# A change to a kernel

A Trainium2 kernel in raw Bass. Each change is traced through the code before it is run; then its result is given, and at the end why.

## The inputs

From the reference program:

~~~python
D_MODEL = 1024
BATCH = 1
SEQ = 512
DEPTH = 1
D_POOL = D_MODEL // 2
POOL_WINDOWS = (2, 4, 8, 16)
POOL_GROUP = D_POOL // len(POOL_WINDOWS)
D_GLA_V = D_MODEL // 2
GLA_HEADS = 4
GLA_DK = (D_GLA_V // 2) // GLA_HEADS
GLA_DV = D_GLA_V // GLA_HEADS
GLA_RANK = 16
GATE_NORM = 16.0
GLA_CHUNK = 64
D_IN = D_POOL + 2 * GLA_HEADS * GLA_DK + 2 * D_GLA_V + 2 * GLA_RANK
N_EXPERTS = 32
N_GROUPS = 4
EXPERTS_PER_GROUP = N_EXPERTS // N_GROUPS
TOP_K = 2
D_FF = 512
MOE_BLOCK = 512
EPS = 1e-6
kernel_name = "hybrid_pool_gla_groupmoe_adaln_encoder"
_drawn_inputs = setup_inputs
def setup_inputs(seed: int = 0) -> dict:
    key = jax.random.key(seed)
    ks = jax.random.split(key, 20)
    f32 = jnp.float32
    nrm = lambda k, shape, scale: jax.random.normal(k, shape, f32) * scale
    L, D = DEPTH, D_MODEL
    return {
        "x": nrm(ks[0], (BATCH, SEQ, D), 1.0),
        "c": nrm(ks[1], (BATCH, D), 1.0),
        "w_mod": nrm(ks[2], (L, D, 6 * D), 0.5 * D ** -0.5),
        "b_mod": nrm(ks[3], (L, 6 * D), 0.02),
        "w_in": nrm(ks[4], (L, D, D_IN), D ** -0.5),
        "w_pool": nrm(ks[5], (L, len(POOL_WINDOWS), POOL_GROUP, POOL_GROUP), POOL_GROUP ** -0.5),
        "pool_scale": 1.0 + nrm(ks[6], (L, D_POOL), 0.02),
        "w_gk_up": nrm(ks[7], (L, 2, GLA_RANK, GLA_HEADS * GLA_DK), GLA_RANK ** -0.5),
        "b_gk": nrm(ks[8], (L, 2, GLA_HEADS * GLA_DK), 0.1),
        "gla_norm_g": 1.0 + nrm(ks[9], (L, GLA_DV), 0.02),
        "w_out": nrm(ks[10], (L, D, D), D ** -0.5),
        "w_router": nrm(ks[11], (D, N_EXPERTS), D ** -0.5),
        "b_router": nrm(ks[12], (N_EXPERTS,), 0.01),
        "w1": nrm(ks[13], (L, N_EXPERTS, D, D_FF), D ** -0.5),
        "w3": nrm(ks[14], (L, N_EXPERTS, D, D_FF), D ** -0.5),
        "w2": nrm(ks[15], (L, N_EXPERTS, D_FF, D), D_FF ** -0.5),
        "final_g": 1.0 + nrm(ks[16], (D,), 0.02),
    }
def setup_inputs(seed=0):
    import zlib
    import numpy as np
    out = dict(_drawn_inputs(seed))
    spreads = {}
    factors = {'pool_scale': 5.452, 'b_gk': 4.255, 'gla_norm_g': 4.331, 'final_g': 2.869}
    for name, (base, spread) in spreads.items():
        noise = np.random.default_rng([zlib.crc32(name.encode()), seed]).standard_normal(out[name].shape)
        drawn = base * np.exp(spread * noise) if base else spread * noise
        out[name] = __import__('jax').numpy.asarray(drawn.astype(out[name].dtype))
    for name, factor in factors.items():
        out[name] = (out[name] * factor).astype(out[name].dtype)
    return out
~~~

## The kernel

This version passes the check below. Parts that the changes do not touch are left out, as marked.

~~~python
from contextlib import ExitStack
import numpy as np
import concourse.bass as bass
from concourse import mybir
F32 = mybir.dt.float32
F32R = mybir.dt.float32r
BF16 = mybir.dt.bfloat16
I32 = mybir.dt.int32
ALU = mybir.AluOpType
ACT = mybir.ActivationFunctionType
AX_X = mybir.AxisListType.X
P = 128
D = 1024
S = 512
KD = D // P
NT = S // P
# ... lines 17 to 23 left out
E_N, G_N, EPG = 32, 4, 8
# ... lines 25 to 27 left out
CAP = 64
PAIRS = E_N // 2
ROUNDS = S // CAP
UNIT = 4096
SLOTS = 8
PRE_SLOTS = 4
UPP = 6
XPAIR = 3
XUNITS = 3
XTRA = S * 2 // CAP
HALVES_FIRST = (0, 2, 4, 6, 1, 3, 5, 7)
AHEAD = 2
BUFS = 4
SC = dict(c=(0, 8), bmod=(8, 24), pscale=(24, 28), bgk=(28, 32), ng=(32, 33), eps=(33, 34))
SC_N = 34
CP = dict(ident=(0, 128), iota=(128, 192), off=(192, 200), tok=(200, 204), quarter=(204, 205))
# ... lines 44 to 83 left out
JOBS = ([f"xT{k}" for k in range(4)] + ["mr0", "xT4", "xT5", "mr2", "xT6", "mcol0", "xT7", "mr1", "mr3", "mcol1"]
# ... lines 85 to 94 left out
JOB = {n: i for i, n in enumerate(JOBS)}
# ... lines 96 to 106 left out
OUT_SCALAR = (["mr0", "mr2", "mr1", "mr3"]
# ... lines 108 to 120 left out
def build(nc, A, out, g2_row, x1_row):
    ctx = ExitStack()
    with ctx:
# ... lines 124 to 129 left out
        def place(name, at, shape, dt=F32):
            n = 1
            for d_ in shape[1:]:
                n *= d_
            assert at + n <= total or dt == BF16
            return nc.alloc_sbuf_tensor_at(name, shape, dt, offset=first + 4 * at)
        assert first + 4 * total <= nc.sbuf_usable_end
        X1, BIG, MID, LOW = (SLOTS * UNIT + i * UNIT for i in range(4))
        YA = SLOTS * UNIT + 4 * UNIT
# ... lines 139 to 149 left out
        w_hi = place("w_hi", 4 * UNIT, [P, DEPTH, 512], F32R)
        w_lo = place("w_lo", 4 * UNIT + DEPTH * 512, [P, DEPTH, 512], F32R)
        wo_hi = place("wo_hi", 4 * UNIT, [P, KD, 512], F32R)
        wo_lo = [place(f"wo_lo{hf}", STREAM[f"wo{hf}"] * UNIT, [P, KD, 512], F32R) for hf in range(2)]
        wr_hi = place("wr_hi", LOW, [P, KD, P], F32R)
        wr_lo = place("wr_lo", LOW + KD * P, [P, KD, P], F32R)
        spread = place("spread", YA, [P, 3 * D])
        g1b, sc2b, sh2b = (spread[:, i * D:(i + 1) * D] for i in range(3))
# ... lines 158 to 167 stand in the diff
        blocks, blocks_to, one32 = (lists[:, 256 + i * 32:288 + i * 32] for i in range(3))
        before_j = lists[:, 384:896].rearrange("p (j e) -> p j e", j=XTRA)
        list_e, list_r = lists[:, 896:912], lists[:, 912:928]
        xg_rows = place("xg_rows", BIG, [P, D])
        slot_tok = place("slot_tok", BIG + D, [P, BUFS, S], F32R)
        g2b = place("g2b", BIG + 3 * D, [P, D])
        onehot_t = place("onehot", LOW, [P, NT, P], F32R)
        after = place("after", 4 * UNIT, [P, 2 * UNIT])
# ... lines 176 to 179 left out
        def take(n):
            at[0] += n
            assert at[0] <= 965
            return keep[:, at[0] - n:at[0]]
        cp = take(CP_N)
        ident, iota, offs, tok, quarter = (cp[:, a:b] for a, b in CP.values())
        cols = take(SC_N)
        col = {n: cols[:, a:b] for n, (a, b) in SC.items()}
        wrt = take(KD * E_N).rearrange("p (k e) -> p k e", k=KD)
        iota32 = take(E_N)
# ... lines 190 to 197 stand in the diff
        modc = take(16)
        cs = take(KD)
        ssq = take(NT)
        table_in = take(1)
        rstd = take(NT)
        b_rt = take(E_N)
        rank_pair = take(NT * 2).rearrange("p (t e) -> p t e", t=NT)
        decay = take(4 * NCH).rearrange("p (a c) -> p a c", a=4)
# ... lines 206 to 247 left out
        h2 = mid[:, :].rearrange("p (t n) -> p t n", t=NT)
# ... lines 249 to 255 left out
        onehot = onehot_t[:, :, :].bitcast(F32)
        xg = low[:, 512:2560].rearrange("p (b k s) -> p b k s", b=2, k=KD)
# ... lines 258 to 260 left out
        bank = [ctx.enter_context(nc.psum_tensor(f"bank{i}", [P, 512], F32)) for i in range(8)]
        def sems(names):
            return [sem(n) for n in names.split()]
        landed = [sem(f"landed{i}") for i in range(SLOTS)] + [sem("landed_middle")]
        x_in = [sem(f"x_in{t}") for t in range(NT)]
        cols_in, ident_in, keep_in, tmp_in, small_in, wr_in, bias_rows_in, bias_in, g2bias_in, mod_summed = sems(
            "cols_in ident_in keep_in tmp_in small_in wr_in bias_rows_in bias_in g2bias_in mod_summed")
        job_done, out_scalar, out_vector = sems("job_done out_scalar out_vector")
        vector_chain, pool_chain = sems("vector_chain pool_chain")
        cs_ready, cb_ready, ssq_ready, std_ready, xn_ready = sems("cs_ready cb_ready ssq_ready std_ready xn_ready")
        h_mixed, h_parts, wr_parts, w_hi_ready, w_lo_ready, chunk_used = sems("h_mixed h_parts wr_parts w_hi_ready w_lo_ready chunk_used")
        cat_hi_ready, cat_lo_ready, h2_saved = sems("cat_hi_ready cat_lo_ready h2_saved")
        pads_zero, pooled, neg_abs, gate_exp, softplus, b_ready = sems("pads_zero pooled neg_abs gate_exp softplus b_ready")
        exp_ready, qe_ready, kd_ready, att_zero = sems("exp_ready qe_ready kd_ready att_zero")
        ss_done, ss_root, rst_ready, cat_ready, mix_scaled, h2_scaled, h2_ready, lgt_done, lgt_out, chosen = sems(
            "ss_done ss_root rst_ready cat_ready mix_scaled h2_scaled h2_ready lgt_done lgt_out chosen")
        g2_saved, g2_in, rows_zero, moe_init = sems("g2_saved g2_in rows_zero moe_init")
        rank_cols, p_ready, gath, turned, xg_ready, pt_psum, pt_ready, w_ready = sems(
            "rank_cols onehot_ready gathered turned xg_ready pt_psum pt_ready w_ready")
        a_done, sil_ready, hid_ready, t_done, hidt_ready = sems(
# ... lines 281 to 290 stand in the diff
        w_mod, w_in, w_out = A["w_mod"][0], A["w_in"][0], A["w_out"][0]
        def rows(w):
            return w.rearrange("(k p) n -> p k n", p=P)
        def unit(slot, k):
            if slot == MIDDLE:
                return mid.rearrange("p (k n) -> p k n", k=k)
            return ring[:, slot, :].rearrange("p (k n) -> p k n", k=k)
# ... lines 298 to 306 left out
        UNITS, XUNIT = [], []
        for p_ in range(PAIRS):
            UNITS += [(p_, k_) for k_ in range(UPP)]
            if p_ == XPAIR:
                XUNIT = list(range(len(UNITS), len(UNITS) + XUNITS))
# ... lines 312 to 319 left out
        def landed_at(n):
            slot = n % SLOTS
            return 16 * (PRE_USES[slot] + len([m for m in range(slot, n + 1, SLOTS) if UNITS[m][0] is not None]))
        def full(eng, name):
            eng.wait_ge(job_done, JOB[name] + 1)
            return bank[JOB[name] % 8]
        def read_out(eng, name):
            if name in OUT_SCALAR:
# ... lines 328 to 341 stand in the diff
            elif name in SUMMED:
                eng.wait_ge(mod_summed, KD * (SUMMED.index(name) + 1))
            elif name in SPLIT:
                count = KD * (SPLIT.index(name) + 1)
                eng.wait_ge(w_hi_ready, count)
                eng.wait_ge(w_lo_ready, count)
            else:
                eng.wait_ge(job_done, JOB["mr" + name[1:]] + 1)
        @block.sync
        def _(sp):
# ... lines 352 to 355 left out
            for name, slot in STREAM.items():
                if arrival(name) > 1:
                    used_up(sp, [n for n in NAMES if STREAM[n] == slot][arrival(name) - 2])
                elif slot == MIDDLE:
                    sp.wait_ge(job_done, JOB["xT7"] + 1)
                sp.dma_start(unit(slot, KD), pre_source(name)).then_inc(landed[slot], 16)
            def expert_unit(n):
# ... lines 363 to 366 left out
                sp.dma_start(unit(slot, kk), w[:, e, :, :]).then_inc(landed[slot], 16)
            sp.wait_ge(g2_saved, 16)
            for n in (0, 3, 2, 1, 4, 5, 6, 7):
                if n < PRE_SLOTS:
                    used_up(sp, [m for m in NAMES if STREAM[m] == n][-1])
                elif n == PRE_SLOTS:
                    sp.wait_ge(job_done, JOB["wo13"] + 1)
                    sp.dma_start(g2b[:, :], g2_row.to_broadcast([P, D])).then_inc(g2_in, 16)
                expert_unit(n)
            sp.wait_ge(moe_init, 1)
            sp.wait_ge(listed, 1)
            blocks_ahead = sp.value_load(extra_n[0:1, 1:2], min_val=AHEAD, max_val=XTRA + AHEAD)
            def slot_used_up(n):
                p, k = UNITS[n]
                if p is None:
                    sp.wait_ge(x_down if k == 2 else x_up, blocks_ahead)
# ... lines 383 to 386 left out
            def extra_units(j):
                e = sp.value_load(extra_e[0:1, bass.ds(j, 1)], min_val=0, max_val=E_N - 1)
                if not isinstance(j, int):
                    sp.wait_ge(x_down, j + AHEAD)
                for n, w, kk in zip(XUNIT, (w1_r, w3_r, w2_r), (KD, KD, KF)):
                    src = w[:, bass.ds(e, 1), :, :].rearrange("p e k n -> p (e k) n")
                    sp.dma_start(unit(n % SLOTS, kk), src).then_inc(x_weights, 16)
# ... lines 394 to 400 left out
            sp.dma_start(tail_fg, A["final_g"].rearrange("(a n) -> a n", a=1).to_broadcast([P, D])).then_inc(tail_in, 16)
# ... lines 402 to 406 left out
        def h2_tile(eng, t):
            eng.wait_ge(h2_ready, t + 1)
# ... lines 409 to 411 left out
        def _(pe):
            mm = nc.tensor.matmul
# ... lines 414 to 598 left out
            def norms_spread():
                pe.wait_ge(rst_ready, 1)
                for h in range(HEADS):
                    b = norm_banks[h]
                    r_ = slice(32 * h, 32 * h + 32)
                    mm(b[:, :], sel[r_, :], rst[r_, :], start=True, stop=True, tile_position=(32 * h, 0)).then_inc(job_done, 1)
# ... lines 605 to 615 left out
            def second_half(t):
# ... lines 617 to 624 left out
                last.then_inc(job_done, 1)
# ... lines 626 to 638 left out
            def h2_transposed(t):
                h2_tile(pe, t)
                for hf in range(2):
# ... lines 642 to 645 left out
                    last.then_inc(job_done, 1)
# ... lines 647 to 663 left out
            logits(3).then_inc(job_done, 1)
# ... lines 665 to 670 left out
            last.then_inc(job_done, 1)
            b = start("cnt")
            for u in range(NT):
                last = mm(b[:, 0:E_N], ones_b, chosen_b[:, u, :], start=u == 0, stop=u == NT - 1)
            last.then_inc(job_done, 1)
            pe.wait_ge(out_vector, len(OUT_VECTOR))
            pe.wait_ge(out_scalar, len(OUT_SCALAR))
# ... lines 678 to 690 stand in the diff
                    last = nc.tensor.transpose(TB[:, k * P:(k + 1) * P], by_k[:, k, :], ident)
                return last
            def slots_to_partitions():
                for e in range(2):
                    for t in range(NT):
                        mm(A1[e * CAP:(e + 1) * CAP, 0:2], onehot[:, t, e * CAP:(e + 1) * CAP],
                           pair_cols[:, t, e, :], start=t == 0, stop=t == NT - 1)
                for t in range(NT):
                    last = nc.tensor.transpose(CA[:, t * P:(t + 1) * P], onehot[:, t, :], ident)
                return last
            def up_product(n0, xb, w):
                bk = (A1, A3)[w]
# ... lines 703 to 708 left out
            def down_half(n0, hf):
                bk = (Y0, Y1)[hf]
                for k in range(KF):
                    for e in range(2):
                        n = n0 + 4 + e
                        last = mm(bk[e * CAP:(e + 1) * CAP, :], hid_t[:, k, e * CAP:(e + 1) * CAP],
                                  unit(n % SLOTS, KF)[:, k, hf * 512:(hf + 1) * 512],
                                  start=k == 0, stop=k == KF - 1)
                return last
            def combine_group(g, buf, hi, lo, bk):
                t, hf = g // 2, g % 2
# ... lines 720 to 744 stand in the diff
                    for hf in range(2):
                        last = mm(Y0[hf * CAP:(hf + 1) * CAP, :], hid_t[:, k, 0:CAP],
# ... lines 747 to 760 stand in the diff
            pe.wait_ge(p_ready, 2)
            pe.wait_ge(pt_ready, 1)
# ... lines 763 to 768 stand in the diff
                to_come = PAIRS - 1 - p
                nxt = min(to_come, 2)
                def weights(k):
                    for e in range(2):
                        n = n0 + 2 * k + e
                        pe.wait_ge(landed[n % SLOTS], landed_at(n))
                def combine(groups):
                    for g in groups:
                        if g >= 4:
                            pe.wait_ge(acc_done, 8 * p - 8 + (g - 3))
                        combine_group(g, (p - 1) % BUFS, y_hi, y_lo, SUM_BANKS[g % 4]).then_inc(c_done, 1)
                pe.wait_ge(xg_ready, 2 * p + 2)
                pe.wait_ge(w_ready, p + 1 + min(to_come, 1))
                if before:
# ... lines 783 to 788 stand in the diff
                    pe.wait_ge(hidt_ready, p)
                    combine(range(4))
                    pe.wait_ge(hid_ready, p)
                weights(1)
                up_product(n0, xg[:, p % 2], 1).then_inc(a_done, 1)
# ... lines 794 to 798 left out
                if nxt > 1:
# ... lines 800 to 802 left out
                    else:
                        pe.wait_ge(pt_ready, 2)
                    pe.wait_ge(sil_ready, p + 1)
# ... lines 806 to 829 stand in the diff
                turn_hid().then_inc(x_t, 1)
                pe.wait_ge(x_ht, j + 1)
# ... lines 832 to 845 stand in the diff
                if i % 4 == 0:
                    pe.wait_ge(yl_ready, 2 * PAIRS - 1 + i // 4)
                combine_group(g, (PAIRS - 1) % BUFS, y_hi, y_lo, EXTRA_BANKS[i]).then_inc(c_done, 1)
        def part_free(eng, c):
            if c >= DEPTH:
                u, k = divmod(c - DEPTH, KD)
                if k < KD - 1:
                    eng.wait_ge(chunk_used, (KD - 1) * u + k + 1)
                else:
                    eng.wait_ge(job_done, JOB[LAST_JOB[u]] + 1)
        def wo_part_free(eng, c):
            hf, k = divmod(c - 4 * KD, KD)
            if hf == 0:
                eng.wait_ge(job_done, JOB["g3"] + 1)
            elif k < KD - 1:
                eng.wait_ge(chunk_used, (KD - 1) * 4 + k + 1)
            else:
                eng.wait_ge(job_done, JOB["wo03"] + 1)
# ... lines 864 to 867 left out
        def _(act):
# ... lines 869 to 872 left out
            for t in range(NT):
# ... lines 874 to 876 left out
                a(rstd[:, t:t + 1], ssq[:, t:t + 1], ACT.Sqrt, bias=col["eps"], scale=1.0 / D).then_inc(std_ready, 1)
            def mod_copy(i):
                b = full(act, f"mr{i}")
                nc.scalar.copy(modr[:, i * 512:(i + 1) * 512], b[:, :]).then_inc(out_scalar, 1)
            def high_parts(c0, c1):
                for c in range(c0, c1):
# ... lines 883 to 885 left out
                    if SPLIT[c // KD][0] == "w":
                        wo_part_free(act, c)
                        nc.scalar.copy(wo_hi[:, c % KD, :], raw_chunk(c)).then_inc(w_hi_ready, 1)
                    else:
                        part_free(act, c)
                        nc.scalar.copy(w_hi[:, c % DEPTH, :], raw_chunk(c)).then_inc(w_hi_ready, 1)
# ... lines 892 to 966 left out
            for i in range(4):
# ... lines 968 to 970 left out
                nc.scalar.copy(kdtok[:, i // 2, i % 2, :, :].rearrange("p t c -> p (t c)"), b[:, :]).then_inc(out_scalar, 1)
            mod_part(10)
            mod_part(11)
            def high_cat(k):
                nc.scalar.copy(cat_hi[k // 4][:, k % 4, :], cat[:, k, :]).then_inc(cat_hi_ready, 1)
            read_out(act, "yp3")
            act.wait_ge(job_done, JOB["upd111"] + 1)
            for k in range(4):
                high_cat(k)
            act.wait_ge(job_done, JOB["mb11"] + 1)
            act.wait_ge(g2_saved, 16)
            high_parts(32, 36)
            for h in range(HEADS):
                b = full(act, f"o{h}")
                a(cat[:, 4 + h, :], b[:, :], ACT.Copy, scale=col["ng"])
                a(sq[:, h, :], b[:, :], ACT.Square).then_inc(out_scalar, 1)
# ... lines 987 to 993 left out
            def row_norm(t):
# ... lines 995 to 998 left out
                else:
                    a(h2[:, t, :], x1[:, t, :], ACT.Square, accum_out=ssq[:, t:t + 1]).then_inc(ssq_ready, 1)
                act.wait_ge(ssq_ready, NT + t + 1)
                a(rstd[:, t:t + 1], ssq[:, t:t + 1], ACT.Sqrt, bias=col["eps"], scale=1.0 / D).then_inc(std_ready, 1)
            def partial_sums(t):
                act.wait_ge(lgt_done, t + 1)
                c = slice(t * P, (t + 1) * P)
                nc.scalar.copy(logits_t[:, c], partial_bank(t)[:, 0:P]).then_inc(lgt_out, 1)
            def rows_turned(t):
                h2_tile(act, t)
                act.dma_start(x1_row[t * P:(t + 1) * P, :], h2[:, t, :]).then_inc(h2_saved, 16)
                for hf in range(2):
                    b = full(act, f"hT{t}{hf}")
                    dst = h2t[:, 4 * hf:4 * hf + 4, t * P:(t + 1) * P]
                    nc.scalar.copy(dst, b[:, :].rearrange("p (k t) -> p k t", k=4)).then_inc(out_scalar, 1)
# ... lines 1014 to 1027 left out
            a(rt_s.rearrange("p t e -> p (t e)"), b[:, 0:NT * E_N], ACT.Sigmoid).then_inc(out_scalar, 1)
            A1, A3, TB, Y0, Y1, G0, G1, CA = bank
            def take_turned(buf, hf):
                return nc.scalar.copy(xg[:, buf, 4 * hf:4 * hf + 4, :].rearrange("p k s -> p (k s)"), (G0, G1)[hf][:, :])
            def take_slots(q, buf):
                act.wait_ge(pt_psum, q + 1)
                nc.scalar.copy(slot_tok[:, buf, :], CA[:, :]).then_inc(pt_ready, 1)
            def turned_rows(q, buf):
                for hf in range(2):
                    act.wait_ge(turned, 2 * q + hf + 1)
                    take_turned(buf, hf).then_inc(xg_ready, 1)
            act.wait_ge(moe_init, 1)
# ... lines 1040 to 1045 stand in the diff
                if p > 0:
                    act.wait_ge(hid_ready, p)
                a(sil, A1[:, :], ACT.Silu).then_inc(sil_ready, 1)
                act.wait_ge(t_done, p + 1)
                nc.scalar.copy(hid_t.rearrange("p k s -> p (k s)"), TB[:, :]).then_inc(hidt_ready, 1)
                if to_come > 1:
# ... lines 1052 to 1070 stand in the diff
                nc.scalar.copy(hid_t.rearrange("p k s -> p (k s)"), TB[:, :]).then_inc(x_ht, 1)
                act.wait_ge(x_yf, j + 1)
                nc.scalar.copy(extra_y_hi[:, :], extra_y_raw[:, :]).then_inc(x_yh, 1)
            act.wait_ge(listed, 1)
# ... lines 1075 to 1081 stand in the diff
                act.wait_ge(acc_done, 8 * (PAIRS - 1) + HALVES_FIRST.index(2 * t + 1) + 1)
                a(h2[:, t, :], acc[:, t, :], ACT.Square, accum_out=ssq[:, t:t + 1]).then_inc(fin_ssq, 1)
                act.wait_ge(fin_ssq, t + 1)
                a(rstd[:, t:t + 1], ssq[:, t:t + 1], ACT.Sqrt, bias=col["eps"], scale=1.0 / D).then_inc(fin_std, 1)
        @block.vector
        def _(dve):
            v = nc.vector
            n_chain = [0]
            def link(ins):
                n_chain[0] += 1
                ins.then_inc(vector_chain, 1)
                dve.wait_ge(vector_chain, n_chain[0])
            dve.wait_ge(cs_ready, 1)
            v.tensor_copy(cb, cs.unsqueeze(2).to_broadcast([P, KD, 32])).then_inc(cb_ready, 1)
# ... lines 1096 to 1104 left out
            def mod_cols(half):
# ... lines 1106 to 1108 left out
                v.scalar_tensor_tensor(modc[:, sc], b[:, sc], 1.0, col["bmod"][:, sc], ALU.add, ALU.add).then_inc(out_vector, 1)
# ... lines 1110 to 1139 left out
            def mod_steps(n0, n1):
                for n in range(n0, n1):
# ... lines 1142 to 1148 left out
                    v.scalar_tensor_tensor(mod_sum[i], unit(slot, KD)[:, k, :], cs[:, k:k + 1], mod_sum[i],
                                           ALU.mult, ALU.add).then_inc(mod_summed, 1)
# ... lines 1151 to 1164 left out
            for i in range(4):
# ... lines 1166 to 1168 left out
                if i // 2 == 0:
                    ins = v.tensor_tensor_scan(t, reset, y, 0.0, ALU.mult, ALU.add)
                else:
                    ins = v.tensor_tensor_scan(t[:, ::-1], reset, y[:, ::-1], 0.0, ALU.mult, ALU.add)
# ... lines 1173 to 1188 left out
            def mod_row(i):
# ... lines 1190 to 1192 left out
                if i < 8:
                    ins = v.tensor_copy(dst[:, c], b[:, :])
                elif i < 10:
                    ins = v.scalar_tensor_tensor(dst[:, c], b[:, :], 1.0, dst[:, c], ALU.add, ALU.add)
                else:
                    ins = v.tensor_tensor(dst[:, c], b[0:1, :], g2bias[:, c], ALU.add)
# ... lines 1199 to 1221 left out
            for d in range(2):
                for pr in range(2):
                    full(dve, f"upd{d}{pr}0")
                    full(dve, f"upd{d}{pr}1")
                    def upd(n):
                        bk = bank[JOB[f"upd{d}{pr}{n % 2}"] % 8]
                        return bk[:, (n // 2) * P:(n // 2 + 1) * P]
                    order = list(range(NCH - 1)) if d == 0 else list(range(NCH - 1, 0, -1))
                    for i, n in enumerate(order):
                        s_out = st[d][:, pr, n if d == 0 else n - 1, :]
                        if i == 0:
                            ins = v.tensor_copy(s_out, upd(n))
                        else:
                            s_in = st[d][:, pr, n - 1 if d == 0 else n, :]
                            ins = v.scalar_tensor_tensor(s_out, s_in, decay[:, 2 * d + pr, n:n + 1], upd(n), ALU.mult, ALU.add)
                        if i < NCH - 2:
                            link(ins)
                        else:
                            ins.then_inc(out_vector, 2)
# ... lines 1241 to 1264 left out
            def residual(hf, t):
# ... lines 1266 to 1269 left out
                return v.tensor_tensor(x1[:, t, c], x1[:, t, c], b[:, :], ALU.add).then_inc(out_vector, 1)
            for t in range(NT):
                residual(0, t)
            def normed(t):
# ... lines 1274 to 1278 left out
                v.tensor_tensor(h2[:, t, :], h2[:, t, :], sh2b, ALU.add).then_inc(h2_ready, 1)
# ... lines 1280 to 1283 left out
            residual(1, 2)
            residual(1, 3)
            normed(2)
# ... lines 1287 to 1292 stand in the diff
            gview = lambda z: z.rearrange("p t (g e) -> p t g e", g=G_N)
            big4 = [P, NT, G_N, EPG]
            iota_g = iota32[:, 0:G_N].unsqueeze(1).to_broadcast([P, NT, G_N])
            iota_e = iota32[:, 0:EPG].unsqueeze(1).to_broadcast([P, NT, EPG])
            link(v.tensor_tensor(rt_sel, rt_s, b_rt.unsqueeze(1).to_broadcast([P, NT, E_N]), ALU.add))
            for t in range(NT):
                for g in range(G_N):
                    ins = v.max(rt_srt[:, t, g, :], rt_sel[:, t, g * EPG:(g + 1) * EPG])
# ... lines 1301 to 1326 left out
            v.tensor_copy(pair_cols[:, :, :, 1], tok.unsqueeze(2).to_broadcast([P, NT, 2]))
            b = full(dve, "rk")
            v.scalar_tensor_tensor(rankm[:, :, 0:E_N], b[:, 0:NT * E_N].rearrange("p (t e) -> p t e", t=NT), 1.0, rt_a,
                                   ALU.add, ALU.mult).then_inc(out_vector, 1)
            b = full(dve, "cnt")
            v.tensor_copy(held, b[:, 0:E_N]).then_inc(out_vector, 1)
            dve.wait_ge(out_vector, len(OUT_VECTOR))
# ... lines 1334 to 1339 stand in the diff
                v.tensor_copy(pair_cols[:, :, :, 0], weights)
                dve.wait_ge(cols_ready, cols_count)
                return v.tensor_tensor(onehot_t[:, :, :].rearrange("p t (e s) -> p (t e) s", e=2),
                                       rank_pair.rearrange("p t e -> p (t e)").unsqueeze(2).to_broadcast([P, NT * 2, CAP]),
                                       iota8, ALU.is_equal)
# ... lines 1345 to 1354 stand in the diff
            def low_part(lo, raw, hi, hf):
                c = slice(hf * 512, (hf + 1) * 512)
                return v.tensor_tensor(lo[:, c], raw[:, c], hi[:, c].bitcast(F32), ALU.subtract)
            def add_group(g, bk):
                t, hf = g // 2, g % 2
                c = slice(hf * 512, (hf + 1) * 512)
                return v.tensor_tensor(acc[:, t, c], acc[:, t, c], bk[:, :], ALU.add)
            def add_up(p, groups):
                for g in groups:
                    dve.wait_ge(c_done, 8 * p - 8 + (g + 1))
                    add_group(g, SUM_BANKS[g % 4]).then_inc(acc_done, 1)
            dve.wait_ge(job_done, len(JOBS))
            dve.wait_ge(out_scalar, len(OUT_SCALAR))
# ... lines 1368 to 1372 left out
            def then(ins):
                n_lists[0] += 1
                ins.then_inc(lists_chain, 1)
                dve.wait_ge(lists_chain, n_lists[0])
# ... lines 1377 to 1383 left out
            then(v.tensor_tensor_scan(blocks_to, one32, blocks, 0.0, ALU.mult, ALU.add))
            then(v.tensor_tensor(before_j, blocks_to.unsqueeze(1).to_broadcast([P, XTRA, E_N]), j_by_e, ALU.is_lt))
            then(v.tensor_reduce(list_e, before_j, AX_X, ALU.add))
            v.tensor_scalar(extra_e, list_e, float(E_N - 1), None, ALU.min)
            then(v.tensor_tensor(before_j, before_j, blocks.unsqueeze(1).to_broadcast([P, XTRA, E_N]), ALU.mult))
            then(v.tensor_reduce(list_r, before_j, AX_X, ALU.add))
            then(v.tensor_tensor(list_r, j_plus_1, list_r, ALU.subtract))
            v.tensor_scalar(extra_r, list_r, float(ROUNDS - 1), None, ALU.min)
# ... lines 1392 to 1397 stand in the diff
                    dve.wait_ge(pt_psum, p + 2)
                    one_hot_pair(p + 2)
                if p > 0:
                    add_up(p, range(4))
                dve.wait_ge(a_done, 2 * p + 2)
                dve.wait_ge(sil_ready, p + 1)
                v.tensor_tensor(hid, sil, A3[:, :], ALU.mult).then_inc(hid_ready, 1)
                if p > 0:
# ... lines 1406 to 1423 stand in the diff
                for hf in range(2):
                    r_ = slice(hf * CAP, (hf + 1) * CAP)
                    ins = v.scalar_tensor_tensor(extra_y_raw[r_, :], Y0[r_, :], w_slot[r_, buf:buf + 1],
                                                 g2b[r_, hf * 512:(hf + 1) * 512], ALU.mult, ALU.mult)
                ins.then_inc(x_yf, 1)
                dve.wait_ge(x_yh, j + 1)
                v.tensor_tensor(extra_y_lo[:, :], extra_y_raw[:, :], extra_y_hi[:, :].bitcast(F32),
# ... lines 1431 to 1442 stand in the diff
            dve.wait_ge(tail_in, 16)
            for t in range(NT):
                dve.wait_ge(fin_std, t + 1)
# ... lines 1446 to 1450 left out
        def _(pool):
            g_ = nc.gpsimd
            n_chain = [0]
            def link(ins):
                n_chain[0] += 1
                ins.then_inc(pool_chain, 1)
                pool.wait_ge(pool_chain, n_chain[0])
            link(g_.memset(spread[:, :], 0.0))
            for i, z in enumerate((g1b, sh2b)):
                pool.dma_start(z[0:1, :], A["b_mod"][:, (2 + i) * D:(3 + i) * D]).then_inc(bias_rows_in, 16)
            pool.wait_ge(job_done, JOB["mcol1"] + 1)
            g_.memset(up, 0.0).then_inc(pads_zero, 1)
            pool.wait_ge(tmp_in, 16)
            pool.wait_ge(wr_parts, 1)
            for g, w in enumerate(WINDOWS):
# ... lines 1466 to 1480 left out
                g_.tensor_tensor(u, src[:, 0:S], u, ALU.subtract).then_inc(pooled, 1)
                pool.wait_ge(pooled, g + 1)
            pool.dma_start(sc2b, A["b_mod"][:, 4 * D:5 * D].to_broadcast([P, D])).then_inc(bias_in, 16)
            pool.wait_ge(job_done, JOB["g3"] + 1)
            pool.dma_start(g2bias, A["b_mod"][:, 5 * D:6 * D]).then_inc(g2bias_in, 16)
            pool.wait_ge(qe_ready, 4)
            g_.memset(scr[:, 0:2048], 0.0).then_inc(att_zero, 1)
            read_out(pool, "mb11")
            pool.dma_start(g2_row, g2row).then_inc(g2_saved, 16)
            h2_tile(pool, NT - 1)
            pool.wait_ge(job_done, JOB["wo13"] + 1)
# ... lines 1492 to 1504 stand in the diff
    from concourse import mybir as _mybir
    from concourse.bass_utils import run_bass_kernel_spmd as _run
# ... lines 1507 to 1523 left out
    arrays.update(const_keep=cp, const_tmp=ct, masks=cm, iota32=i32)
# ... lines 1525 to 1531 left out
    x1_row = nc.dram_tensor("x1_rows", (S, D), F32, kind="Internal").ap()
# ... lines 1533 to 1535 left out
~~~

## The check

Each version is built for the chip and then run in the instruction-level simulator with its race detector on. The run must end, and the outputs must be finite and agree with the reference within bounds. A version can fail by a data race, a semaphore race, a deadlock, NaN or inf, wrong values, a read of memory that it has not written, or a refusal by the build. The simulator fills memory that was never written with NaN and refuses most reads of bytes that still belong to an earlier tile.

## Change 1, to the kernel above

~~~diff
--- before.py
+++ after.py
@@ -158,10 +158,11 @@
         y_hi = place("y_hi", YA, [P, D], F32R)
         y_raw = place("y_raw", YA + D, [P, D])
         y_lo = place("y_lo", YA + D, [P, D], F32R)
-        extra_rows = place("extra_rows", YA + 2 * D, [P, 512])
-        extra_y_hi = place("extra_y_hi", YA + 2 * D, [P, 512], F32R)
+        extra_rows = place("extra_rows", MID, [P, D])
+        extra_slots = place("extra_slots", YA + 2 * D, [P, S], F32R)
         extra_y_raw = place("extra_y_raw", YA + 2 * D + 512, [P, 512])
         extra_y_lo = place("extra_y_lo", YA + 2 * D + 512, [P, 512], F32R)
+        extra_y_hi = place("extra_y_hi", LOW + 2560, [P, 512], F32R)
         lists = place("lists", YA + 2 * D, [P, D])
         held = lists[:, 0:32]
         over = lists[:, 32:256].rearrange("p (e r) -> p e r", e=E_N)
@@ -190,8 +191,8 @@
         rankm = take(NT * (E_N + 2)).rearrange("p (t e) -> p t e", t=NT)
         gwt = take(NT * (E_N + 2)).rearrange("p (t e) -> p t e", t=NT)
         pair_cols = take(NT * 4).rearrange("p (t e c) -> p t e c", t=NT, e=2)
-        w_slot = take(BUFS)
-        row_of = take(BUFS).bitcast(I32)
+        w_slot = take(BUFS + 1)
+        row_of = take(BUFS + 1).bitcast(I32)
         extra_e = take(XTRA).bitcast(I32)
         extra_r = take(XTRA).bitcast(I32)
         extra_n = take(2).bitcast(I32)
@@ -281,10 +282,10 @@
             "up_done sil_ready hid_ready hid_transposed hidt_ready")
         y_done, yf_ready, yh_ready, yl_ready, c_done, acc_done = sems(
             "down_done yf_ready yh_ready yl_ready combined acc_done")
-        listed, x_weights, x_cols, x_hot, x_gath, x_rows, x_turn, x_xg, x_up, x_sil, x_hid = sems(
-            "extra_listed extra_weights extra_cols extra_hot extra_gathered extra_rows_ready extra_turned extra_xg extra_up extra_silu extra_hid")
-        x_t, x_ht, x_down, x_yf, x_yh, x_yl, x_c, x_end, lists_chain = sems(
-            "extra_transposed extra_hidt extra_down extra_yf extra_yh extra_yl extra_combined extra_end lists_chain")
+        listed, x_weights, x_rank, x_hot, x_slots, x_cols, x_pt, x_gath, x_turn, x_xg, x_up, x_sil, x_hid = sems(
+            "extra_listed extra_weights extra_rank extra_hot extra_slots extra_cols extra_slots_ready extra_gathered extra_turned extra_xg extra_up extra_silu extra_hid")
+        x_t, x_ht, x_down, x_yf, x_yh, x_yl, x_c, x_added, x_end, lists_chain = sems(
+            "extra_transposed extra_hidt extra_down extra_yf extra_yh extra_yl extra_combined extra_added extra_end lists_chain")
         fin_table, tail_in, fin_ssq, fin_std, fin_rec, fin, stored = sems(
             "fin_table tail_in fin_ssq fin_std fin_rec fin stored")
         block = ctx.enter_context(nc.Block())
@@ -328,14 +329,21 @@
                 eng.wait_ge(out_scalar, OUT_SCALAR.index(name) + 1)
             else:
                 eng.wait_ge(out_vector, OUT_VECTOR.index(name) + 1)
-        def further_rounds(eng, extra_round):
-            blocks = eng.value_load(extra_n[0:1, 0:1], min_val=0, max_val=XTRA)
+        def count_of_blocks(eng):
+            return eng.value_load(extra_n[0:1, 0:1], min_val=0, max_val=XTRA)
+        def first_round(eng, begin):
+            with eng.If(count_of_blocks(eng) > 0):
+                begin(0)
+        def further_rounds(eng, go_on, begin=None):
+            blocks = count_of_blocks(eng)
             with eng.If(blocks > 0):
-                extra_round(0)
+                go_on(0)
                 with eng.If(blocks > 1):
                     with eng.Fori(1, XTRA) as j:
                         with eng.If(blocks > j):
-                            extra_round(j)
+                            if begin is not None:
+                                begin(j)
+                            go_on(j)
         def used_up(eng, name):
             if name[:2] == "wo":
                 eng.wait_ge(job_done, JOB[f"{name}3"] + 1)
@@ -678,13 +686,14 @@
             A1, A3, TB, Y0, Y1, G0, G1, CA = bank
             SUM_BANKS = (TB, CA, Y0, Y1)
             EXTRA_BANKS = (TB, CA, A1, A3, G0, G1, Y1, Y0)
-            def turn_rows():
-                by_k = xg_rows[:, :].rearrange("s (p k) -> s k p", k=KD)
+            BLOCK_BANKS = (A1, A3, TB, CA, G0, G1, Y1, Y0)
+            def turn_rows(rows_, done):
+                by_k = rows_[:, :].rearrange("s (p k) -> s k p", k=KD)
                 for k in range(KD):
                     g = (G0, G1)[k // 4]
                     last = nc.tensor.transpose(g[:, (k % 4) * P:(k % 4 + 1) * P], by_k[:, k, :], ident)
                     if k % 4 == 3:
-                        last.then_inc(turned, 1)
+                        last.then_inc(done, 1)
             def turn_hid():
                 by_k = hid.rearrange("s (p k) -> s k p", k=KF)
                 for k in range(KF):
@@ -720,25 +729,11 @@
                 c = slice(hf * 512, (hf + 1) * 512)
                 mm(bk[:, :], slot_tok[:, buf, t * P:(t + 1) * P], hi[:, c], start=True, stop=False)
                 return mm(bk[:, :], slot_tok[:, buf, t * P:(t + 1) * P], lo[:, c], start=False, stop=True)
-            def extra_gather():
-                for t in range(NT):
-                    by_k = h2[:, t, :].rearrange("s (p k) -> s p k", k=KD)
-                    for kh in range(2):
-                        r = slice(kh * CAP, (kh + 1) * CAP)
-                        mm(G0[r, :].rearrange("s (p k) -> s p k", k=4), onehot[:, t, r], by_k[:, :, 4 * kh:4 * kh + 4],
-                           start=t == 0, stop=t == NT - 1)
-            def extra_turn():
-                by_k = extra_rows[:, :].rearrange("s (p k) -> s k p", k=4)
-                for j in range(4):
-                    last = nc.tensor.transpose(G1[:, j * P:(j + 1) * P], by_k[:, j, :], ident)
-                return last
             def extra_up_product(xb):
-                for j in range(4):
-                    for kh in range(2):
-                        for at_, w in ((0, 1), (1, 0)):
-                            last = mm(A1[at_ * CAP:(at_ + 1) * CAP, :], xb[:, j, kh * CAP:(kh + 1) * CAP],
-                                      unit(XUNIT[w] % SLOTS, KD)[:, 4 * kh + j, :],
-                                      start=j == 0 and kh == 0, stop=j == 3 and kh == 1)
+                for k in range(KD):
+                    for at_, w in ((0, 1), (1, 0)):
+                        c = slice(at_ * CAP, (at_ + 1) * CAP)
+                        last = mm(A1[c, :], xb[:, k, c], unit(XUNIT[w] % SLOTS, KD)[:, k, :], start=k == 0, stop=k == KD - 1)
                 return last
             def extra_down_product():
                 for k in range(KF):
@@ -747,14 +742,14 @@
                                   unit(XUNIT[2] % SLOTS, KF)[:, k, hf * 512:(hf + 1) * 512],
                                   start=k == 0, stop=k == KF - 1)
                 return last
-            def extra_combine_group(g, buf, bk):
+            def extra_combine_group(g, bk):
                 t, hf = g // 2, g % 2
                 r = slice(hf * CAP, (hf + 1) * CAP)
-                mm(bk[:, :], slot_tok[r, buf, t * P:(t + 1) * P], extra_y_hi[r, :], start=True, stop=False)
-                return mm(bk[:, :], slot_tok[r, buf, t * P:(t + 1) * P], extra_y_lo[r, :], start=False, stop=True)
+                mm(bk[:, :], extra_slots[r, t * P:(t + 1) * P], extra_y_hi[r, :], start=True, stop=False)
+                return mm(bk[:, :], extra_slots[r, t * P:(t + 1) * P], extra_y_lo[r, :], start=False, stop=True)
             def turn(q):
                 pe.wait_ge(gath, 16 * q + 16)
-                turn_rows()
+                turn_rows(xg_rows, turned)
             pe.wait_ge(moe_init, 1)
             pe.wait_ge(p_ready, 1)
             slots_to_partitions().then_inc(pt_psum, 1)
@@ -763,6 +758,11 @@
             pe.wait_ge(w_ready, 1)
             slots_to_partitions().then_inc(pt_psum, 1)
             turn(0)
+            def extra_begin(j):
+                pe.wait_ge(pt_ready, XPAIR + 2)
+                pe.wait_ge(w_ready, XPAIR + 2)
+                pe.wait_ge(x_hot, j + 1)
+                slots_to_partitions().then_inc(x_slots, 1)
             def pair(p):
                 n0 = FIRST[p]
                 before = p > 0
@@ -783,6 +783,8 @@
                     pe.wait_ge(sil_ready, p)
                 weights(0)
                 up_product(n0, xg[:, p % 2], 0).then_inc(a_done, 1)
+                if p == XPAIR + 1:
+                    pe.wait_ge(x_end, pe.value_load(extra_n[0:1, 1:2], min_val=AHEAD, max_val=XTRA + AHEAD))
                 if before:
                     pe.wait_ge(yl_ready, 2 * p)
                     pe.wait_ge(pt_ready, p + 1 + min(to_come, 1))
@@ -806,24 +808,22 @@
                     slots_to_partitions().then_inc(pt_psum, 1)
                 if nxt > 0:
                     turn(p + 1)
+                if p == XPAIR - 1:
+                    first_round(pe, extra_begin)
                 weights(2)
                 if before:
                     pe.wait_ge(acc_done, 8 * p)
                 pe.wait_ge(hidt_ready, p + 1)
                 for hf in range(2):
                     down_half(n0, hf).then_inc(y_done, 1)
-            def extra_round(j):
+            def extra_go_on(j):
                 p = XPAIR
-                xb, buf = xg[:, p % 2], (p + 3) % BUFS
+                xb = xg[:, p % 2]
                 pe.wait_ge(xg_ready, 2 * p + 4)
-                pe.wait_ge(pt_ready, p + 3)
-                pe.wait_ge(w_ready, p + 3)
-                pe.wait_ge(x_hot, j + 1)
-                extra_gather()
-                slots_to_partitions().then_inc(x_gath, 1)
-                pe.wait_ge(x_rows, j + 1)
-                extra_turn().then_inc(x_turn, 1)
-                pe.wait_ge(x_xg, j + 1)
+                pe.wait_ge(x_gath, 16 * j + 16)
+                turn_rows(extra_rows, x_turn)
+                pe.wait_ge(x_cols, j + 1)
+                pe.wait_ge(x_xg, 2 * j + 2)
                 pe.wait_ge(x_weights, 48 * j + 48)
                 extra_up_product(xb).then_inc(x_up, 1)
                 pe.wait_ge(x_hid, j + 1)
@@ -832,14 +832,17 @@
                 pe.wait_ge(yl_ready, 2 * p + 2)
                 extra_down_product().then_inc(x_down, 1)
                 pe.wait_ge(x_yl, j + 1)
+                pe.wait_ge(x_pt, j + 1)
                 for i, g in enumerate(HALVES_FIRST):
-                    extra_combine_group(g, buf, EXTRA_BANKS[i]).then_inc(x_c, 1)
-                pe.wait_ge(x_end, j + 1)
+                    extra_combine_group(g, BLOCK_BANKS[i]).then_inc(x_c, 1)
+                pe.wait_ge(x_added, 8 * j + 2)
+                if not isinstance(j, int):
+                    pe.wait_ge(x_added, 8 * j + 8)
             pe.wait_ge(listed, 1)
             for p in range(PAIRS):
                 pair(p)
                 if p == XPAIR:
-                    further_rounds(pe, extra_round)
+                    further_rounds(pe, extra_go_on, extra_begin)
             pe.wait_ge(pt_ready, PAIRS)
             pe.wait_ge(sil_ready, PAIRS)
             for i, g in enumerate(HALVES_FIRST):
@@ -1040,6 +1043,9 @@
             for q in range(2):
                 take_slots(q, q)
             turned_rows(0, 0)
+            def extra_begin(j):
+                act.wait_ge(x_slots, j + 1)
+                nc.scalar.copy(extra_slots[:, :], CA[:, :]).then_inc(x_pt, 1)
             def pair(p):
                 to_come = PAIRS - 1 - p
                 act.wait_ge(a_done, 2 * p + 1)
@@ -1052,19 +1058,16 @@
                     take_slots(p + 2, (p + 2) % BUFS)
                 if to_come > 0:
                     turned_rows(p + 1, (p + 1) % 2)
+                if p == XPAIR - 1:
+                    first_round(act, extra_begin)
                 for hf in range(2):
                     c = slice(hf * 512, (hf + 1) * 512)
                     act.wait_ge(yf_ready, 2 * p + 1 + hf)
                     nc.scalar.copy(y_hi[:, c], y_raw[:, c]).then_inc(yh_ready, 1)
-            def extra_round(j):
-                p = XPAIR
-                buf = (p + 3) % BUFS
-                act.wait_ge(x_gath, j + 1)
-                nc.scalar.copy(extra_rows[:, :], G0[:, :]).then_inc(x_rows, 1)
-                nc.scalar.copy(slot_tok[:, buf, :], CA[:, :])
-                nc.scalar.copy(w_slot[:, buf:buf + 1], A1[:, 0:1])
-                act.wait_ge(x_turn, j + 1)
-                nc.scalar.copy(xg[:, p % 2, 0:4, :].rearrange("p k s -> p (k s)"), G1[:, :]).then_inc(x_xg, 1)
+            def extra_go_on(j):
+                for hf in range(2):
+                    act.wait_ge(x_turn, 2 * j + hf + 1)
+                    take_turned(XPAIR % 2, hf).then_inc(x_xg, 1)
                 act.wait_ge(x_up, j + (AHEAD + 1))
                 a(sil[0:CAP, :], A1[CAP:2 * CAP, :], ACT.Silu).then_inc(x_sil, 1)
                 act.wait_ge(x_t, j + 1)
@@ -1075,7 +1078,7 @@
             for p in range(PAIRS):
                 pair(p)
                 if p == XPAIR:
-                    further_rounds(act, extra_round)
+                    further_rounds(act, extra_go_on, extra_begin)
             a(rstd[:, 0:1], col["eps"], ACT.Sqrt).then_inc(fin_table, 1)
             act.wait_ge(fin_table, 1)
             for t in range(NT):
@@ -1287,6 +1290,7 @@
             normed(3)
             dve.sem_inc(x_up, AHEAD)
             dve.sem_inc(x_down, AHEAD)
+            dve.sem_inc(x_end, AHEAD)
             dve.sem_inc(moe_init, 1)
             dve.wait_ge(keep_in, 48)
             read_out(dve, "lg")
@@ -1334,6 +1338,7 @@
             A1, A3, TB, Y0, Y1, G0, G1, CA = bank
             SUM_BANKS = (TB, CA, Y0, Y1)
             EXTRA_BANKS = (TB, CA, A1, A3, G0, G1, Y1, Y0)
+            BLOCK_BANKS = (A1, A3, TB, CA, G0, G1, Y1, Y0)
             iota8 = iota.unsqueeze(1).to_broadcast([P, NT * 2, CAP])
             def one_hot(ranks, weights, off, cols_ready, cols_count):
                 v.tensor_scalar(rank_pair, ranks, off, None, ALU.add).then_inc(cols_ready, 1)
@@ -1345,10 +1350,12 @@
             def one_hot_pair(q):
                 e = slice(2 * q, 2 * q + 2)
                 return one_hot(rankm[:, :, e], gwt[:, :, e], 0.0, rank_cols, q + 1).then_inc(p_ready, 1)
+            def to_columns(buf):
+                v.tensor_copy(w_slot[:, buf:buf + 1], A1[:, 0:1])
+                return v.tensor_scalar(row_of[:, buf:buf + 1], A1[:, 1:2], float(S), None, ALU.add)
             def slot_columns(q, buf):
                 dve.wait_ge(pt_psum, q + 1)
-                v.tensor_copy(w_slot[:, buf:buf + 1], A1[:, 0:1])
-                v.tensor_scalar(row_of[:, buf:buf + 1], A1[:, 1:2], float(S), None, ALU.add).then_inc(w_ready, 1)
+                to_columns(buf).then_inc(w_ready, 1)
             def weighted(raw, buf, hf):
                 c = slice(hf * 512, (hf + 1) * 512)
                 return v.scalar_tensor_tensor(raw[:, c], (Y0, Y1)[hf][:, :], w_slot[:, buf:buf + 1], g2b[:, c], ALU.mult, ALU.mult)
@@ -1392,6 +1399,13 @@
             v.tensor_copy(extra_n[:, 0:1], blocks_to[:, E_N - 1:E_N])
             v.tensor_scalar(extra_n[:, 1:2], blocks_to[:, E_N - 1:E_N], float(AHEAD), None, ALU.add).then_inc(listed, 1)
             dve.wait_ge(g2_in, 16)
+            def extra_begin(j):
+                e = dve.value_load(extra_e[0:1, bass.ds(j, 1)], min_val=0, max_val=E_N - 1)
+                r = dve.value_load(extra_r[0:1, bass.ds(j, 1)], min_val=0, max_val=ROUNDS - 1)
+                one_hot(rankm[:, :, bass.ds(e, 1)].to_broadcast([P, NT, 2]), gwt[:, :, bass.ds(e, 1)].to_broadcast([P, NT, 2]),
+                        offs[:, bass.ds(r, 1)], x_rank, j + 1).then_inc(x_hot, 1)
+                dve.wait_ge(x_slots, j + 1)
+                to_columns(BUFS).then_inc(x_cols, 1)
             def pair(p):
                 to_come = PAIRS - 1 - p
                 if to_come > 1:
@@ -1406,18 +1420,15 @@
                     add_up(p, range(4, 8))
                 if to_come > 1:
                     slot_columns(p + 2, (p + 2) % BUFS)
+                if p == XPAIR - 1:
+                    first_round(dve, extra_begin)
                 for hf in range(2):
                     dve.wait_ge(y_done, 2 * p + 1 + hf)
                     weighted(y_raw, p % BUFS, hf).then_inc(yf_ready, 1)
                     dve.wait_ge(yh_ready, 2 * p + 1 + hf)
                     low_part(y_lo, y_raw, y_hi, hf).then_inc(yl_ready, 1)
-            def extra_round(j):
-                p = XPAIR
-                buf = (p + 3) % BUFS
-                e = dve.value_load(extra_e[0:1, bass.ds(j, 1)], min_val=0, max_val=E_N - 1)
-                r = dve.value_load(extra_r[0:1, bass.ds(j, 1)], min_val=0, max_val=ROUNDS - 1)
-                one_hot(rankm[:, :, bass.ds(e, 1)].to_broadcast([P, NT, 2]), gwt[:, :, bass.ds(e, 1)].to_broadcast([P, NT, 2]),
-                        offs[:, bass.ds(r, 1)], x_cols, j + 1).then_inc(x_hot, 1)
+            def extra_go_on(j):
+                buf = BUFS
                 dve.wait_ge(x_sil, j + 1)
                 v.tensor_tensor(hid[0:CAP, :], sil[0:CAP, :], A1[0:CAP, :], ALU.mult).then_inc(x_hid, 1)
                 dve.wait_ge(x_down, j + (AHEAD + 1))
@@ -1431,12 +1442,13 @@
                                 ALU.subtract).then_inc(x_yl, 1)
                 for i, g in enumerate(HALVES_FIRST):
                     dve.wait_ge(x_c, j * 8 + (i + 1))
-                    ins = add_group(g, EXTRA_BANKS[i])
-                ins.then_inc(x_end, 1)
+                    add_group(g, BLOCK_BANKS[i]).then_inc(x_added, 1)
+                dve.wait_ge(x_added, 8 * j + 8)
+                dve.sem_inc(x_end, 1)
             for p in range(PAIRS):
                 pair(p)
                 if p == XPAIR:
-                    further_rounds(dve, extra_round)
+                    further_rounds(dve, extra_go_on, extra_begin)
             for i, g in enumerate(HALVES_FIRST):
                 dve.wait_ge(c_done, 8 * (PAIRS - 1) + i + 1)
                 add_group(g, EXTRA_BANKS[i]).then_inc(acc_done, 1)
@@ -1492,13 +1504,29 @@
             g_.memset(xg_rows[:, :], 0.0).then_inc(rows_zero, 1)
             pool.wait_ge(rows_zero, 1)
             pool.wait_ge(h2_saved, 16 * NT)
+            def gather(rows_, buf):
+                return g_.indirect_dma_start(rows_[:, :], None, x1_row,
+                                             bass.IndirectOffsetOnAxis(ap=row_of[:, buf:buf + 1], axis=0),
+                                             bounds_check=S - 1, oob_is_err=False)
+            def extra_gather(j):
+                pool.wait_ge(x_cols, j + 1)
+                if j == 0:
+                    pool.wait_ge(out_scalar, len(OUT_SCALAR))
+                    pool.wait_ge(job_done, len(JOBS))
+                else:
+                    pool.wait_ge(x_turn, 2 * j)
+                gather(extra_rows, BUFS).then_inc(x_gath, 16)
             for q in range(PAIRS):
                 pool.wait_ge(w_ready, q + 1)
                 if q > 0:
                     pool.wait_ge(turned, 2 * q)
-                g_.indirect_dma_start(xg_rows[:, :], None, x1_row,
-                                      bass.IndirectOffsetOnAxis(ap=row_of[:, q % BUFS:q % BUFS + 1], axis=0),
-                                      bounds_check=S - 1, oob_is_err=False).then_inc(gath, 16)
+                gather(xg_rows, q % BUFS).then_inc(gath, 16)
+                if q == XPAIR + 1:
+                    pool.wait_ge(listed, 1)
+                    blocks = count_of_blocks(pool)
+                    for j in range(XTRA):
+                        with pool.If(blocks > j):
+                            extra_gather(j)
 def kernel(**inputs):
     import numpy as _np
     import concourse.bacc as _bacc
~~~

### Trace

**1. Hunks in order.**
- 158: `extra_rows` moves to MID as [P, 1024]. `extra_slots` takes YA+2D, and `extra_y_hi` moves to LOW+2560.
- 190: `w_slot` and `row_of` each gain one column.
- 281: semaphores `x_rank`, `x_slots`, `x_pt`, `x_added` are new, `x_rows` goes, `x_cols` is redefined.
- 328: `first_round` and `begin`/`go_on` are new.
- 678-747: `BLOCK_BANKS` is new, `turn_rows` gets parameters, and the up product and combine are rewritten.
- 763-832, PE: `extra_begin(0)` runs inside pair 2, `extra_go_on` runs after pair 3, and pair 4 waits on `x_end`.
- 1040-1075, ACT: `extra_slots` copied from CA, then `take_turned`.
- 1287-1431, DVE: `x_end` gets AHEAD, `to_columns(BUFS)` is new, and each add increments `x_added`.
- 1492, Pool: `extra_gather` by indirect DMA after gather 4.

**2. Space in `keep`.** The visible takes, with CP_N 205 and NCH 8, are 205+34+256+32 = 527, then 136+136+16+5+5+16+16+2 = 859, then 16+8+4+1+4+32+8+32 = 964. The bound is `assert at[0] <= 965`. It holds, provided the left-out lines take no more than one further word.

**3. MID as gather target.** Does the gather overwrite h2 tile 0 while it is needed? Pool has waited `h2_saved` 16*NT, then `out_scalar` and `job_done` at their totals, so the row stores and the transposes are done. The block no longer reads `h2`. Slots with no row keep old h2 values, which were written and are finite. The unused slots' columns in `onehot` are zero. Nothing wrong here.

**4. `extra_slots` over `lists`.** ACT writes it after `act.wait_ge(listed, 1)`, and the increment sits on DVE's last printed use of the lists. Words 0-511 do not meet `extra_y_raw` at 512. Clean.

**5. `extra_y_hi` at LOW+2560.** xg ends at LOW+2560, so this region shares words with one of the buffers defined in lines 258 to 260, which are left out. If that is `sil`: the extra sil is consumed before `x_hid`, y_hi is written after `x_yf`, and PE's combine precedes the next `x_up` or `a_done` that lets ACT write sil again. Matmuls complete in program order, so that order holds.

**6. Deadlock through pair 2.** In pair 2, DVE finishes `slot_columns(4)` (`w_ready` 5), sets `x_rank` 1 and `x_hot` 1, and waits for `x_slots` 1. PE reaches `extra_begin(0)` after `turn(3)`, which needs gather 3 and so `w_ready` 4. PE waits `pt_ready` 5, `w_ready` 5 and `x_hot` 1, all reachable. Pool gathers row set 4, then waits `x_cols` 1, then gathers. `x_gath` 16 frees `extra_go_on(0)`. Pair 5's gather comes later on Pool and is needed only in pair 4. No cycle.

**7. Who reads A1 after `extra_begin(0)`?** PE's `slots_to_partitions().then_inc(x_slots, 1)` writes A1[:, 0:2] and CA. DVE waits `x_slots` 1, then `to_columns(BUFS).then_inc(x_cols, 1)` reads A1 columns 0 and 1. ACT copies CA and increments `x_pt`.

**8. When is A1 next written, and after which waits?** PE continues pair 2 with weights(2), `acc_done` 16, `hidt_ready` 3 and the two down halves. Pair 3 then waits `xg_ready` 8, `w_ready` 3+1+1 = 5, `sil_ready` 3 and landed(0). Next comes `up_product(n0, xg[:, p % 2], 0)`, whose bank is `(A1, A3)[0]`, which is A1.
- `acc_done` 16 is set by DVE in pair 2's `add_up(p, range(4, 8))`, ahead of `slot_columns(4)`, so ahead of `first_round`.
- `w_ready` 5 is `slot_columns(4)`, also ahead of it.
- `hidt_ready` 3, `sil_ready` 3 and `xg_ready` 8 are ACT's, set before ACT's own `extra_begin`.
- The landed waits are on weight loads. Part of `slot_used_up` is left out, so an ordering cannot be read there, and no printed line gives one.

None of these follows `to_columns(BUFS)`. `pe.wait_ge(x_cols, j + 1)` stands only in `extra_go_on`, after pair 3. `pe.wait_ge(yl_ready, 2 * p)` = 6 would follow DVE's read, but it stands after the up product. So DVE's read of A1 and PE's write of A1 are unordered.

**9. Is CA equally open?** Pair 3's `combine` writes CA after `yl_ready` 6. DVE sets that after `yh_ready`, which ACT sets after its CA copy on a strict FIFO. CA is covered; only A1 is missed.

**10. The same question at `extra_go_on(0)`.** Pair 3 runs slots for pair 5 into A1, and DVE's `slot_columns(5)` reads it and sets `w_ready` 6. The removed `extra_round` waited `w_ready` p+3 = 6 and `pt_ready` 6. The new code waits `xg_ready` 10, `x_gath` 16, `x_cols` 1, `x_xg` 2 and `x_weights` 48 before `extra_up_product` writes A1. `xg_ready` is ACT's, `x_gath` rests on `w_ready` 5 at most, and `x_cols` 1 dates from pair 2. `yl_ready` 8 comes only after the up product. This is a second unordered pair on A1.

**11. Later rounds and the end.** For j = 1, `x_hot` 2 follows DVE's `x_added` 8, so CA and A1 are free. With one block, PE leaves after `x_added` 2, when A1 and A3 are read. Pair 4 then waits for `x_end` = blocks + 2 before touching CA, TB, Y0 and Y1. These counts agree.

**12. Does the branch run?** It runs only if some expert holds more than 64 tokens. The mean is 32 (1024 picks over 32 experts), but the adaLN shift is shared by every token and moves each router logit by roughly 0.3 of its spread. An expert at two or three times the mean is likely, so blocks > 0 is likely.

**13. Weighing.** The Trainium skill's PSUM page says a TensorE write and a VectorE access to one bank and quadrant need a semaphore between them, since the hardware does not arbitrate. The A1 hole of step 8 is met first and the one of step 10 next. In usual timing DVE reads long before the write, so the values may be right, but a detector that follows ordering should report a race. No deadlock, space fault or unwritten read was found. The forecast is a data race on A1.

Verdict before the run: it fails with a data race (chance of passing: 12 in 100).

### Result

The version failed with a data race.

~~~text
PsumBankConflict: PSUM bank conflict (core 0): PE WRITE(bank0) and the earlier DVE READ(bank0) both use PSUM bank 0, partitions 0-31, and nothing orders them: the earlier instruction is DVE instruction #355 and engine PE is only synchronized with DVE instructions through #353.
Prior Instruction I-5195 : DVE TensorScalarPtr out=[dt.int32@keep_54_set+824:[[965, 128], [1, 1]]] in=[dt.float32@bank0_set+1:[[512, 128], [1, 1]], 512] op0=AluOpType.add reverse0=False op1=AluOpType.bypass reverse1=False apply_transpose=False is_tensor_scalar_addr=False is_scalar_tensor_tensor=False is_tensor_tensor_scan=False negate_second_output=False  update:S[extra_cols]++1
Current Instruction I-2132 :  PE Matmult wait:S[landed3]>=112 out=[dt.float32@bank0_set:[[512, 64], [1, 512]]] in=[dt.float32@ring_49_set+8192:[[32768, 128], [1, 512]], dt.float32@low_52_set+1536:[[4096, 128], [1, 64]]] start_tensor_calc=True stop_tensor_calc=False tile_size=(128, 64) tile_position=(0, 0) 
~~~

## Trying a fix

Step 8 found it: bank 0 is A1, DVE #355 is the `extra_cols` update of `to_columns(BUFS)`, and I-2132 is pair 3's up product. PE, synchronized only through #353, must wait `x_cols` in `extra_begin`. Step 10's omission needs `w_ready` 6 before `extra_up_product`.

~~~diff
--- before.py
+++ after.py
@@ -764,4 +764,5 @@
                 pe.wait_ge(x_hot, j + 1)
                 slots_to_partitions().then_inc(x_slots, 1)
+                pe.wait_ge(x_cols, j + 1)
             def pair(p):
                 n0 = FIRST[p]
@@ -823,5 +824,5 @@
                 pe.wait_ge(x_gath, 16 * j + 16)
                 turn_rows(extra_rows, x_turn)
-                pe.wait_ge(x_cols, j + 1)
+                pe.wait_ge(w_ready, p + 3)
                 pe.wait_ge(x_xg, 2 * j + 2)
                 pe.wait_ge(x_weights, 48 * j + 48)
~~~

`x_cols` now follows both DVE reads of A1 before PE leaves `extra_begin`; `w_ready` 6 covers `slot_columns(5)` before the block's product. After `x_slots`, DVE needs nothing further from PE to set `x_cols`, and it sets `w_ready` 6 before pair 3's `y_done` waits, so neither wait closes a cycle. Counts and space stay unchanged. The remaining risk is a hidden fault in the moved regions or the bank handover, but the printed orders there hold, so a pass is likely. Chance of passing: 82 in 100.

The patched version passed the check.

The run confirms that the order added suffices; it was not run on a chip. The reported fault is cured, with more order than needed: the `x_cols` wait in pair 2 also holds back `down_half`, though the next A1 write is in pair 3. The cause's "Step 10's omission needs `w_ready` 6" is false: `x_xg` 2 already follows `slot_columns(5)`. No run tested that wait alone.

## Why change 1 failed

The deciding rule is the message's: a TensorE write and a VectorE read of one bank and quadrant must be ordered. The Trainium skill's PSUM page agrees, since hardware does not arbitrate them. Before the change, ACT read A1 into `w_slot` before raising `x_xg`, and `extra_round` waited for that before its up product. A chip could collide or read overwritten columns; not run.

The trace in hindsight. Steps 7 and 8 decided it, and their pair is the reported one. Step 10 is false: "This is a second unordered pair on A1." `extra_go_on` waits for `x_xg` 2. ACT raises it after its pair 3 copies, which waited for `yf_ready` 7 and 8; DVE raises those after `slot_columns(5)`. The read is therefore ordered before `extra_up_product` without the patched version's `w_ready` wait. Step 13's "the one of step 10 next" falls with it. Step 2's column count is confirmed up to `row_of` by keep+824, and its bound by the row width 965. Step 12 guessed that the branch runs; the `extra_cols` update, inside the If, settles that. Step 5 rested on left-out lines.

To carry over. When a change borrows a PSUM bank earlier in a loop, check that the next writer waits, directly or through another engine's later increments, for every reader of the borrowed contents; a wait placed in a later section does not protect an intervening write.
